# A change to a kernel

A Trainium2 kernel in raw Bass. Each change is traced through the code before it is run; then its result is given, and at the end why.

## The inputs

From the reference program:

~~~python
D_MODEL = 1024
BATCH = 1
SEQ = 1024
DEPTH = 1
SSM_GROUP = 16
SSM_STATE = 64
SSM_WIDTH = D_MODEL // 2
SSM_GROUPS = SSM_WIDTH // SSM_GROUP
HEAD_DIM = 64
ATTN_PATTERNS = ((128, 1), (512, 4), (2048, 16))
N_PATTERNS = len(ATTN_PATTERNS)
HEADS_PER_PATTERN = (D_MODEL // 2) // HEAD_DIM
N_ATTN_HEADS = N_PATTERNS * HEADS_PER_PATTERN
ATTN_WIDTH = N_ATTN_HEADS * HEAD_DIM
ATTN_OUT = HEADS_PER_PATTERN * HEAD_DIM
BLOCK = 128
N_IN = SSM_WIDTH + 3 * ATTN_WIDTH + 2 * D_MODEL
D_FF = 2816
CONV_WIDTH = 3
EPS = 1e-6
kernel_name = "hybrid_s5_dilated_attn_convffn"
_drawn_inputs = setup_inputs
def setup_inputs(seed: int = 0) -> dict:
    key = jax.random.key(seed)
    ks = jax.random.split(key, 24)
    f32 = jnp.float32
    def nrm(k, shape, scale):
        return jax.random.normal(k, shape, f32) * scale
    gp = (DEPTH, SSM_GROUPS, SSM_STATE)
    return {
        'x': nrm(ks[0], (BATCH, SEQ, D_MODEL), 1.0),
        'norm_mix_g': 1.0 + nrm(ks[1], (DEPTH, D_MODEL), 0.02),
        'w_in': nrm(ks[2], (DEPTH, D_MODEL, N_IN), D_MODEL ** -0.5),
        'ssm_lambda_re': -0.5 * jnp.exp(nrm(ks[3], gp, 0.05)),
        'ssm_lambda_im': jnp.broadcast_to(jnp.pi * jnp.arange(SSM_STATE, dtype=f32), gp) + nrm(ks[4], gp, 0.01),
        'ssm_log_dt': jax.random.uniform(ks[5], (DEPTH, SSM_GROUPS), f32, math.log(1e-3), math.log(1e-1)),
        'ssm_b_re': nrm(ks[6], (DEPTH, SSM_GROUPS, SSM_STATE, SSM_GROUP), (2 * SSM_GROUP) ** -0.5),
        'ssm_b_im': nrm(ks[7], (DEPTH, SSM_GROUPS, SSM_STATE, SSM_GROUP), (2 * SSM_GROUP) ** -0.5),
        'ssm_c_re': nrm(ks[8], (DEPTH, SSM_GROUPS, SSM_GROUP, SSM_STATE), SSM_STATE ** -0.5),
        'ssm_c_im': nrm(ks[9], (DEPTH, SSM_GROUPS, SSM_GROUP, SSM_STATE), SSM_STATE ** -0.5),
        'ssm_d': nrm(ks[10], (DEPTH, SSM_WIDTH), 1.0),
        'glu_w_val': nrm(ks[11], (DEPTH, SSM_WIDTH, D_MODEL), SSM_WIDTH ** -0.5),
        'glu_w_gate': nrm(ks[12], (DEPTH, SSM_WIDTH, D_MODEL), SSM_WIDTH ** -0.5),
        'q_norm_g': 1.0 + nrm(ks[13], (DEPTH, HEAD_DIM), 0.02),
        'k_norm_g': 1.0 + nrm(ks[14], (DEPTH, HEAD_DIM), 0.02),
        'w_attn_up': nrm(ks[15], (DEPTH, ATTN_OUT, D_MODEL), ATTN_OUT ** -0.5),
        'w_out': nrm(ks[16], (DEPTH, D_MODEL, D_MODEL), D_MODEL ** -0.5),
        'norm_ffn_g': 1.0 + nrm(ks[17], (DEPTH, D_MODEL), 0.02),
        'ffn_w_gate': nrm(ks[18], (DEPTH, D_MODEL, D_FF), D_MODEL ** -0.5),
        'ffn_w_up': nrm(ks[19], (DEPTH, D_MODEL, D_FF), D_MODEL ** -0.5),
        'ffn_conv_w': nrm(ks[20], (DEPTH, CONV_WIDTH, D_FF), CONV_WIDTH ** -0.5),
        'ffn_conv_b': nrm(ks[21], (DEPTH, D_FF), 0.01),
        'ffn_w_down': nrm(ks[22], (DEPTH, D_FF, D_MODEL), D_FF ** -0.5),
    }
def setup_inputs(seed=0):
    import zlib
    import numpy as np
    out = dict(_drawn_inputs(seed))
    spreads = {}
    factors = {'norm_mix_g': 6.747,
     'ssm_lambda_re': 8.0,
     'ssm_lambda_im': 2.804,
     'ssm_log_dt': 2.904,
     'ssm_b_re': 3.929,
     'ssm_b_im': 3.977,
     'ssm_c_re': 3.93,
     'ssm_c_im': 4.009,
     'q_norm_g': 8.0,
     'k_norm_g': 8.0,
     'norm_ffn_g': 3.701,
     'ffn_conv_b': 8.0}
    for name, (base, spread) in spreads.items():
        noise = np.random.default_rng([zlib.crc32(name.encode()), seed]).standard_normal(out[name].shape)
        drawn = base * np.exp(spread * noise) if base else spread * noise
        out[name] = __import__('jax').numpy.asarray(drawn.astype(out[name].dtype))
    for name, factor in factors.items():
        out[name] = (out[name] * factor).astype(out[name].dtype)
    return out
~~~

## The kernel

This version passes the check below. Parts that the changes do not touch are left out, as marked.

~~~python
from contextlib import ExitStack
import numpy as np
import concourse.bass as bass
from concourse import mybir
F32 = mybir.dt.float32
F32R = mybir.dt.float32r
ALU = mybir.AluOpType
ACT = mybir.ActivationFunctionType
P = 128
T = 1024
D = 1024
KC = D // P
HT = 512
DH = 64
HEADS = 8
HP = HEADS // 2
DIL = (1, 4, 16)
# ... lines 18 to 65 left out
def bass_hybrid_block(nc, xT, wblocks, wup, masks, consts, gmix, gffn, gqk, lam, bmat, cmat, dsk, cw, smallc, out):
    ctx = ExitStack()
    with ctx:
# ... lines 69 to 84 left out
        ident, blk_ones, ones = cst_s[:, 0], cst_s[:, 1], cst_s[:, 2]
# ... lines 86 to 133 left out
        with ExitStack() as s:
            sb = tensors(s)
            qkv_t = [[sb(f"{x}{g}", [P, T]) for x in ("qn", "kn", "vv")] for g in range(2)]
            sp = sb("sp", [P, 4, 2, 256])
            ptr = sb("ptr", [P, 2, HT])
            vt = sb("vt", [P, T])
            qkv_t.append([sb(f"{x}2", [P, T]) for x in ("qn", "kn", "vv")])
            qn, kn = ([t[i] for t in qkv_t] for i in range(2))
            vv = [t[2][:].rearrange("p (c d) -> p c d", d=P) for t in qkv_t]
# ... lines 143 to 150 left out
        with ExitStack() as s:
# ... lines 152 to 157 left out
            sd = sb("sd", [P, 2, 2, 8])
            utmp = sb("utmp", [P, CH, NCH])
            seed_t = sb("seed_t", [P, T])
            st_t = sb("st_t", [P, P])
# ... lines 162 to 248 left out
        negm, den = sd[:, 0], sd[:, 1]
        LAST = 3 * HP - 1
        bank = [ctx.enter_context(nc.psum_tensor(f"bank{i}", [P, HT], F32)) for i in range(8)]
        b_proj, b_nb, b_s, b_t, b_o = bank[0:2], bank[2], bank[3:5], bank[5], bank[6:8]
# ... lines 253 to 263 left out
        pev, sq_done, ss_done, rn_done, nrm_done = (sem(x) for x in ("pev", "sq_done", "ss_done", "rn_done", "nrm_done"))
        vt_done, vev_done = sem("vt_done"), sem("vev_done")
        s_done, smx_done, exp_done, t_done, tev, pv_done = (sem(x) for x in ("s_done", "smx_done", "exp_done", "t_done", "tev", "pv_done"))
        mask_in = [sem(f"mask_in{g}") for g in range(NPAT)]
        st_copied, st_out, new_in, wgt_in, wgt_exp, wgt_done, wgt_out = (
            sem(x) for x in ("st_copied", "st_out", "new_in", "wgt_in", "wgt_exp", "wgt_done", "wgt_out"))
        o_raw = sem("o_raw")
        mt_done, d_read, ab_in, merged = (sem(x) for x in ("mt_done", "d_read", "ab_in", "merged"))
# ... lines 272 to 283 left out
        t2_done, kt_ev, ln_done = sem("t2_done"), sem("kt_ev"), sem("ln_done")
# ... lines 285 to 312 left out
            return {I_A11: w[:, 0, 0:HT], I_A12: w[:, 0, HT:], "A21": w[:, 1, 0:HT], I_A22: w[:, 1, HT:],
                    I_S1: st[:, S_1], I_S2: st[:, S_2], I_S4: st[:, S_4], I_S3: st[:, S_3]}
        def conv_w(f2, p):
            return cws[:].rearrange("p (a b) c -> p b a c", b=2)[:, p, f2, :]
        def dbank(q, m):
            return bank[(3, 4, 5, 6) [m] if q % 2 == 0 else (7, 0, 1, 2)[m]][:]
        def down_weight(t):
            q, c = divmod(t, NK)
            if q in (M_1, M_2, M_4):
                rows = wblocks[116 + c + (NK if q != M_1 else 0)]
            else:
                rows = wsum_scr[0 if q in (M_6, M_7) else 1, c]
            return half(rows, 1 if q in (M_4, M_7, M_5) else 0)
        def b_part(c, k, h):
            return half(ff[:, c + NK * k, :], h)
        def down_act(t):
            q, c = divmod(t, NK)
            return b_part(c, *{M_1: (0, 0), M_2: (1, 0), M_6: (0, 0), M_7: (0, 1), M_5: (0, 1), M_4: (1, 0), M_3: (1, 1)}[q])
        def x1_part(d, m, h):
            return half((x1a, x1b)[d][:, m, :], h)
        def half(ap, h):
            return ap[:, h * HT:(h + 1) * HT]
        def by_residue(ap, g, h):
            dil = DIL[g]
            n = T // dil
            return ap.rearrange("p (r i) -> p i r", r=dil)[:, h * n // 2:(h + 1) * n // 2, :]
        def natural(ap, g, h):
            dil = DIL[g]
            v = ap.rearrange("p (i r) -> p r i", r=dil)
            return half(ap, h).rearrange("p (r i) -> p r i", r=1) if dil == 1 else v[:, h * dil // 2:(h + 1) * dil // 2, :]
        def in_chunk(ap, g):
            return ap[0:2 * KC].rearrange("p (r k) -> p k r", r=DIL[g])
        def by_token(ap, g):
            return ap[0:2 * KC].rearrange("p (k r) -> p k r", r=DIL[g])
        def merge_no(hp, ag):
            return 2 * hp + ag - 1
        def split2(ap, g):
            dil = DIL[g]
# ... lines 351 to 356 stand in the diff
                b = B_ALOOP + 10 * hp
                slot(3 * hp + 1, 1, b, 3 * hp, 0, hp)
                slot(3 * hp + 2, 2, b + 3, 3 * hp + 1, 1, hp)
                ublock(hp, b + 6)
                slot(3 * hp + 3, 0, b + 7, 3 * hp + 2, 2, hp)
            last = 3 * (HP - 1)
            slot(last + 1, 1, B_AEND, last, 0, HP - 1)
            slot(last + 2, 2, B_AEND + 3, last + 1, 1, HP - 1)
            slot(None, None, None, last + 2, 2, HP - 1)
        block = ctx.enter_context(nc.Block())
        @block.sync
        def _(sp_):
            def load(n, src, par, cols=1024, first=False):
                if not first:
                    sp_.wait_ge(lo_done, n - 1)
                sp_.dma_start(raw[par][:, 0:cols], src).then_inc(loaded[par], 16)
            sp_.dma_start(lam_s[:], lam).then_inc(lam_in, 16)
            sp_.dma_start(small[:], smallc).then_inc(small_in, 16)
            sp_.dma_start(gm[:], gmix).then_inc(gm_in, 16)
            for k in range(KC):
                if k < 2:
                    load(k, wblocks[k], k, first=True)
                sp_.dma_start(x0[:, k, :], xT[k]).then_inc(x_in[k], 16)
            for g in range(NPAT):
                sp_.dma_start(mask[g][:], masks[g, 0]).then_inc(mask_in[g], 16)
            load(2, wblocks[2], 0)
            def save_u(hp):
                sp_.wait_ge(pev, 20 * hp + 20)
                sp_.dma_start(u_scr.rearrange("(q c) t -> q c t", c=P)[hp],
                              utmp[:].rearrange("p j k -> p (j k)")).then_inc(u_out, 16)
            def load_bc(it):
                sp_.dma_start(b_in[:], bmat.rearrange("p a (b g) c -> b p a g c", g=GB)[it]).then_inc(bc_in, 16)
                sp_.dma_start(c_in[:], cmat.rearrange("p a (b g) c -> b p a g c", g=GB)[it]).then_inc(bc_in, 16)
            def load_uu(it):
                for n in range(CH):
                    sp_.dma_start(uu[GC * n:GC * (n + 1)],
                                  u_scr.rearrange("(b g c) (j k) -> j b c g k", g=GB, c=GC, k=NCH)[CH - 1 - n, it]).then_inc(u_in, 16)
            def load_rt(it):
# ... lines 395 to 397 left out
            def spread(a, hp, ag):
                sp_.wait_ge(st_copied, a + 1)
                if a:
                    sp_.wait_ge(new_in, 64 * a)
                sp_.dma_start(stat_scr.rearrange("i x (s q) -> (i x s) q", q=P), st_t[0:32, :]).then_inc(st_out, 16)
# ... lines 403 to 412 left out
            def weights(m):
# ... lines 414 to 419 left out
                for x in range(2):
                    sp_.dma_start(ab[DH * x:DH * (x + 1)], wgt_scr[:, x].unsqueeze(0).broadcast_to([DH, 2, T])).then_inc(ab_in, 16)
# ... lines 422 to 450 left out
            sp_.wait_ge(pv_done, 8 * 11)
# ... lines 452 to 457 left out
            sp_.wait_ge(nrm_done, 4 * 12)
# ... lines 459 to 584 left out
            def load_ff(g, rows, h=None):
                for f in rows:
                    x, y = ff[:, f, :], ff_scr[f]
                    if h is not None:
# ... lines 589 to 644 left out
        def _(pool):
# ... lines 646 to 658 left out
            def ssm_powers():
# ... lines 660 to 666 left out
                for u in range(2):
                    r, g = slice(NST * u, NST * (u + 1)), slice(NGROUP // 2 * u, NGROUP // 2 * (u + 1))
# ... lines 669 to 692 left out
            def ssm_signs():
                for dst, src, f in ((g_b, ei, -1.0), (g_c, ei, sgn), (g_d, er, -1.0)):
                    last = pool.tensor_scalar(dst[:].rearrange("p g n -> p n g"), src[:], f, None, ALU.mult)
# ... lines 696 to 720 left out
            def c_table(it, dst, x, y, lo_, n, done):
# ... lines 722 to 724 left out
                chain.link(pool.tensor_tensor(dst[:], cr, c0, ALU.mult))
                chain.link(pool.tensor_tensor(ttmp[:, :, 0:n], ci, c1, ALU.mult))
                chain.link(pool.tensor_tensor(dst[:], dst[:], ttmp[:, :, 0:n], ALU.add))
# ... lines 728 to 732 left out
            def qk_scale(n, g, b, gi):
                pool.wait_ge(rn_done, 4 * n + gi + 1)
                pool.wait_ge(pev, 2 * (b + gi // 2) + gi % 2 + 1)
                dst = by_residue((qn if gi < 2 else kn)[g][:, :], g, gi % 2)
                src = rn[:, gi % 2, :].rearrange("p (i r) -> p i r", r=DIL[g])
                pool.tensor_tensor(dst, dst, src, ALU.mult).then_inc(nrm_done, 1)
# ... lines 739 to 759 left out
            def rescale(a, ag, hp, h):
                nm = natural(num[:, :], ag, h)
                if ag == 1:
                    pool.wait_ge(d_read, 2 * a + 1)
# ... lines 764 to 767 left out
            def weigh(a, ag, hp, h):
                nm = natural(num[:, :], ag, h)
                pool.wait_ge(d_read, 2 * a + h + 2)
                pool.tensor_tensor(nm, nm, split2(t_num[:, h, :], ag), ALU.add).then_inc(merged, 1)
            def slot(n, g, b, a, ag, hp):
                par0 = {0: 0, 1: 1, 2: 0}.get(g)
                for j in range(12):
                    if n is not None and j % 4 == 0:
                        k = j // 4 + 1
                        lo(b + k, (par0 + k) % 2)
                    if n is not None and j in (4, 6, 8, 10):
# ... lines 779 to 791 left out
                    if n is None and j == 0:
# ... lines 793 to 795 left out
                    if n is None and j == 4:
                        lo(B_E1 + 1, 1)
                if n is None:
# ... lines 799 to 885 left out
        def _(pe):
# ... lines 887 to 898 left out
            def sum_squares(n, gi):
                pe.wait_ge(sql_done, 4 * n + gi + 1)
                nc.tensor.matmul(b_nb[:], ones_r[:], sqh[:, gi % 2, :], start=True, stop=False)
                nc.tensor.matmul(b_nb[:], ones_r[:], sql[:], start=False, stop=True).then_inc(ss_done, 1)
            def first():
                pe.wait_ge(cst_in, 16)
                for i in range(NWARM):
                    nc.tensor.matmul(b_o[1][:, 0:2 * P], ident, cst_s[:, 1:3], start=True, stop=True)
                for k in range(KC + LAG):
# ... lines 908 to 918 left out
                    if c >= 0:
                        for h in range(2):
                            last = mm3(b_s[h][:], 1, cols, [c], hhi, hlo, h, c == 0, c == KC - 1)
                            if c == KC - 1:
                                last.then_inc(groups, 1)
                    if k == KC - 1:
                        pe.wait_ge(xadd_done, KC - 1)
                        for h, bk in enumerate((b_t, b_nb)):
# ... lines 927 to 929 left out
                for i in range(4):
                    h, part = i // 2, i % 2
                    last = mm3(b_o[h][:], 0, cols, range(4 * part, 4 * part + 4), hhi, hlo, h, part == 0, part == 1)
                    if part:
                        last.then_inc(groups, 1)
                    if i:
                        pe.wait_ge(ln_done, i)
                    sum_squares(0, i)
            def ublock(hp, n):
                ready(n)
                for h in range(2):
                    pe.wait_ge(pev, 2 * n + h - 1)
                    mm3(b_proj[h][:], 1, cols, range(KC), hhi, hlo, h, True, True).then_inc(groups, 1)
            def quarter(n, par, i):
                h, part = i // 2, i % 2
                if part == 0:
                    if h == 0:
                        ready(n)
                    pe.wait_ge(pev, 2 * n + h - 1)
                last = mm3(b_proj[h][:], par, cols, range(4 * part, 4 * part + 4), hhi, hlo, h, part == 0, part == 1)
                if part == 1:
                    last.then_inc(groups, 1)
            def slot(n, g, b, a, ag, hp):
                par0 = {0: 0, 1: 1, 2: 0}.get(g)
                for j in range(12):
                    if n is None and j < 4:
                        quarter(B_U3, 1, j)
                    if n is None and j in GB0_STEPS:
                        quarter(B_E1, 0, GB0_STEPS.index(j))
                    if n is not None:
                        blk, h, part = j // 4, j // 2 % 2, j % 2
                        if part == 0:
                            if h == 0:
                                ready(b + blk)
                            pe.wait_ge(pev, 2 * (b + blk) + h - 1)
                        last = mm3(b_proj[h][:], (par0 + blk) % 2, cols, range(4 * part, 4 * part + 4), hhi, hlo, h,
                                   part == 0, part == 1)
                        if part == 1:
                            last.then_inc(groups, 1)
# ... lines 969 to 976 stand in the diff
                                pe.wait_ge(vev_done, 2 * a + 1)
                            for c in range(4):
                                last = nc.tensor.transpose(b_nb[:, c * P:(c + 1) * P], vt[:, (4 * j + c) * P:(4 * j + c + 1) * P], ident)
                            last.then_inc(vt_done, 1)
                    if n is not None and j in (3, 5, 7, 9):
# ... lines 982 to 1035 stand in the diff
            def tables(it, first=False):
                pe.wait_ge(tb_done, it + 1)
                if not first:
                    pe.wait_ge(y_ev, 2 * it)
                for sub in range(2):
                    for q4 in range(4):
                        gl = 4 * sub + q4
                        last = nc.tensor.transpose(bank[4 + sub][:, q4 * P:(q4 + 1) * P], tb[:, gl].rearrange("p n c -> p (n c)"), ident)
                    last.then_inc(tr_done, 1)
            def taps(it):
                pe.wait_ge(gt_done, it + 1)
                for sub in range(2):
                    for q4 in range(4):
                        gl = 4 * sub + q4
                        last = nc.tensor.matmul(bank[6 + sub][0:GC, q4 * P:(q4 + 1) * P], tb[:, gl, 0, :],
                                                gg[:, gl, 0:CH].rearrange("p n c -> p (n c)"), start=True, stop=True)
                last.then_inc(kt_done, 1)
            def chunk_inputs(it):
                pe.wait_ge(w1_done, 2 * it + 2)
                pe.wait_ge(kt_ev, it + 1)
                pe.wait_ge(u_in, 16 * CH * (it + 1))
                for sub in range(2):
                    for q4 in range(4):
                        gl = 4 * sub + q4
                        nc.tensor.matmul(bank[4 + 2 * sub][:, q4 * P:(q4 + 1) * P], w1[:, gl], uu[:, gl], start=True, stop=True)
                        last = nc.tensor.matmul(bank[5 + 2 * sub][:, q4 * P:(q4 + 1) * P], w1p[:, gl], uu[:, gl], start=True, stop=True)
                    last.then_inc(v_done, 1)
            def chunk_outputs(it):
                pe.wait_ge(state_done, it + 1)
                pe.wait_ge(m_in, 16 * CH * (it + 1))
                pe.wait_ge(gp_done, it + 1)
                for sub in range(2):
                    for q4 in range(4):
                        gl = 4 * sub + q4
                        ps = bank[4 + sub][:, q4 * P:(q4 + 1) * P]
                        nc.tensor.matmul(ps, mm_[:, gl], uu[:, gl], start=True, stop=False)
                        nc.tensor.matmul(ps, gg[:, gl, 1:].rearrange("p n c -> p (n c)"), ww[:, gl], start=False, stop=False)
                        last = nc.tensor.matmul(ps, gp[:, gl].rearrange("p n c -> p (n c)"), wt[:, gl], start=False, stop=True)
                    last.then_inc(y_done, 1)
            def gate(m, par, h, part, bk=None):
                if part == 0 and not bk:
                    pe.wait_ge(gpre, 2 * m + h - 1)
                last = mm3((bk or bank[h])[:], par, cols, range(4 * part, 4 * part + 4), hhi, hlo, h, part == 0, part == 1)
                if part:
                    last.then_inc(groups, 1)
            def up(m, par, h):
                pe.wait_ge(zb_done, 2 * m + h + 1)
                mm3(bank[2 + h][:], par, cols, range(HP), ohi, olo, h, True, True).then_inc(groups, 1)
            def e1(it, outputs=False):
                for p in range(2):
                    m, n = 2 * it + p, B_E1 + 4 * it + 2 * p
                    ready(n)
                    gate(m, 0, 0, 0)
                    if p == 0:
                        if outputs:
                            chunk_outputs(it - 1)
                        tables(it)
                    gate(m, 0, 0, 1)
                    gate(m, 0, 1, 0)
                    if p == 0:
                        taps(it)
                    gate(m, 0, 1, 1)
                    (chunk_inputs, chunk_outputs)[p](it)
                    ready(n + 1)
# ... lines 1100 to 1106 stand in the diff
            tables(0, first=True)
            gate(1, 1, 1, 0)
            gate(1, 1, 1, 1)
            pe.wait_ge(o_raw, 2)
            taps(0)
            chunk_inputs(0)
            ready(B_E1 + 2)
            for k in range(HP):
                pe.wait_ge(osplit, k + 1)
                for h in range(2):
                    if k == 0:
                        pe.wait_ge(zb_done, h + 1)
                        if h:
                            pe.wait_ge(gpre, 2 * 1 + 1)
                    last = mm3(bank[2 + h][:], 0, cols, [k], ohi, olo, h, k == 0, k == HP - 1)
                    if k == HP - 1:
                        last.then_inc(groups, 1)
            ready(B_E1 + 3)
            up(1, 1, 0)
            up(1, 1, 1)
            e1(1, outputs=True)
            e1(2)
            e1(3)
            for m in range(KC):
                ready(B_E2 + m)
                for h in range(2):
                    pe.wait_ge(gpre, 2 * KC + 2 * m + h - 1)
                    mm3(bank[h][:], m % 2, cols, range(KC), hhi, hlo, h, True, True).then_inc(groups, 1)
            pe.wait_ge(zb_done, 2 * KC + 2)
            for m in range(KC):
                ready(B_VG + m)
                for w in range(2):
                    for h in range(2):
                        pe.wait_ge(t2_done, 2 * m + h + 1)
                        for k in range(HP):
                            if m == w == h == 0:
                                pe.wait_ge(ysplit, k + 1)
                            last = mm3(bank[2 + 2 * w + h][:], m % 2, lambda k: (4 * w + k) * P, [k], yhi, ylo, h, k == 0, k == HP - 1)
# ... lines 1145 to 1196 left out
            def product(i, u, x):
                pe.wait_ge(lo_p, SLOTS * u + i)
                a, b = piece[i]
                for c in range(KC // 2):
                    r = slice(c * P, (c + 1) * P)
# ... lines 1202 to 1238 left out
            def down_free(q, m):
                if q == M_1 and m == 1:
                    pe.wait_ge(copied, NU)
                elif q == M_1 and m == 2:
                    pe.wait_ge(cdone, SUMS * (NU - 1) + N_G0)
                elif q == M_1 and m == 3:
                    pe.wait_ge(cdone, SUMS * (NU - 1) + N_U2)
                elif q == M_2 and m == 0:
                    pe.wait_ge(ff_done, 2 * NF + 4)
                elif q == M_3:
                    pe.wait_ge(down_snap, m + 1)
                elif q > M_3:
                    pe.wait_ge(down_read, 4 * (q - M_6) + m + 1)
            def down_tile_mm(t, m):
                q, c = divmod(t, NK)
                r, ps = slice(m * P, (m + 1) * P), dbank(q, m)
# ... lines 1255 to 1278 left out
        def _(act):
# ... lines 1280 to 1292 left out
            for k in range(KC):
                act.wait_ge(x_in[k], 16)
                act.activation(hhi[:, k, :], x0[:, k, :], ACT.Copy, scale=gm[:, k:k + 1]).then_inc(hhi_done, 1)
# ... lines 1296 to 1300 left out
            for dst, src in ((gf, gffn), (dsk_s, dsk)):
                act.dma_start(dst[:], src).then_inc(const_in, 16)
# ... lines 1303 to 1308 left out
            def square(n, g, b, gi):
                act.wait_ge(pev, 2 * (b + gi // 2) + gi % 2 + 1)
                if gi >= 2:
                    act.wait_ge(ss_done, 4 * n + gi - 1)
                x = by_residue((qn if gi < 2 else kn)[g][:, :], g, gi % 2)
                act.activation(sqh[:, gi % 2, :].rearrange("p (i r) -> p i r", r=DIL[g]), x, ACT.Square)
                act.activation(sq[:, gi % 2, :].rearrange("p (i r) -> p i r", r=DIL[g]), x, ACT.Square).then_inc(sq_done, 1)
            def rnorm(n, gi, free):
                act.wait_ge(ss_done, 4 * n + gi + 1)
                if free:
                    act.wait_ge(nrm_done, 4 * n + gi - 1)
                act.activation(rn[:, gi % 2, :], b_nb[:], ACT.Ln, scale=1.0 / DH, bias=epsc).then_inc(ln_done, 1)
                act.wait_ge(ln_done, 4 * n + gi + 1)
                if gi >= 2:
                    act.activation(rn[:, gi % 2, :], rn[:, gi % 2, :], ACT.Exp, scale=-0.5).then_inc(rn_done, 1)
                    return
                act.activation(rn[:, gi % 2, :], rn[:, gi % 2, :], ACT.Exp, scale=-0.5).then_inc(rq_done, 1)
                act.wait_ge(rq_done, 2 * n + gi + 1)
                act.activation(rn[:, gi % 2, :], rn[:, gi % 2, :], ACT.Copy, scale=gq[:, 0:1]).then_inc(rn_done, 1)
            def first():
                act.wait_ge(gqk_done, 1)
                for n in range(1, 9):
                    last = act.activation(mg[:, n], pr[:, 1], ACT.Exp, scale=float(n))
                last.then_inc(prep_a, 1)
                rms(rs0, (b_t, b_nb), 0)
                square(0, 0, 0, 0)
                for gi in range(4):
                    if gi < 3:
                        square(0, 0, 0, gi + 1)
                    rnorm(0, gi, gi >= 2)
            def ublock(hp, n):
                pass
            def weights_exp(hp, ag):
                act.wait_ge(wgt_in, merge_no(hp, ag) + 1)
                act.activation(wgt[0:2 * KC], wgt[0:2 * KC], ACT.Exp).then_inc(wgt_exp, 1)
            def slot(n, g, b, a, ag, hp):
                for j in range(12):
                    if a and ag != 1 and j == 0:
# ... lines 1347 to 1362 stand in the diff
                        act.wait_ge(smx_done, 4 * a + j // 2 + 1)
                        for s_ in (j, j + 1):
                            s0 = keys(ag, s_)
                            for x in range(2):
                                last = act.activation(sp[:, s_ % 4, x, s0:], sp[:, s_ % 4, x, s0:], ACT.Exp,
                                                      bias=negm[:, x, s_:s_ + 1], accum_out=den[:, x, s_:s_ + 1])
                            last.then_inc(exp_done, 1)
                    if a is not None and j == 8 and hp < HP - 1:
                        act.dma_start(mask[ag][:], masks[ag, hp + 1]).then_inc(mask_in[ag], 16)
                    if n is None and j in (9, 11):
                        h = j // 11
                        act.wait_ge(pv_done, 8 * a + 4 * h + 4)
                        act.wait_ge(merged, 2 * merge_no(hp, ag) + h + 1)
                        act.activation(t_num[:, h, :], b_o[h][:], ACT.Copy).then_inc(o_raw, 1)
                if n is None:
                    weights_exp(hp, ag)
            stage_a(act, first, slot, ublock)
            def sigmoid_b(it, p, h):
                act.wait_ge(gpre, 4 * it + 2 * p + h + 1)
                act.activation(half(zb[p][:], h), half(zb[p][:], h), ACT.Sigmoid).then_inc(sg_done, 1)
            def e1(it, first=False, last=False):
                if first:
                    act.wait_ge(u_out, 16 * HP + 1)
                else:
                    act.wait_ge(y_out, 16 * CH * it)
                for sub in range(2):
                    act.wait_ge(tr_done, 2 * it + sub + 1)
                    v = bank[4 + sub][:].rearrange("p (g s) -> p g s", s=P)
                    r = slice(4 * sub, 4 * sub + 4)
                    act.activation(w1[:, r], v, ACT.Copy)
                    act.activation(w1p[:, r, 0:NST], v[:, :, NST:], ACT.Copy)
                    act.activation(w1p[:, r, NST:], v[:, :, 0:NST], ACT.Copy, scale=-1.0).then_inc(w1_done, 1)
                if not first:
                    sigmoid_b(it, 0, 0)
                act.wait_ge(kt_done, it + 1)
                act.activation(kt[:, 0:4], bank[6][0:GC, :].rearrange("p (g s) -> p g s", s=P), ACT.Copy)
                act.activation(kt[:, 4:8], bank[7][0:GC, :].rearrange("p (g s) -> p g s", s=P), ACT.Copy).then_inc(kt_ev, 1)
                if not first:
# ... lines 1401 to 1412 left out
                for h in range(2):
# ... lines 1414 to 1417 left out
                    for sub in range(2):
                        act.wait_ge(y_done, 2 * it + sub + 1)
                        act.activation(w1p[:, 4 * sub:4 * sub + 4], bank[4 + sub][:].rearrange("p (g s) -> p g s", s=P),
                                       ACT.Copy).then_inc(y_ev, 1)
# ... lines 1422 to 1425 left out
            def o_hi(q):
                act.wait_ge(*((o_in[q], 16) if q < HP - 1 else (merged, 4 * HP + 2)))
                act.activation(ohi[:, q, :], o_st[:, q % 2, :] if q < HP - 1 else num[:], ACT.Copy).then_inc(ohi_done, 1)
# ... lines 1429 to 1437 left out
            for q in range(HP):
# ... lines 1439 to 1444 left out
                act.activation(yhi[:, q, :], gt[:, q % 2, :], ACT.Copy).then_inc(ysplit_hi, 1)
            def z_hi(k):
                act.wait_ge(z_done, 2 * k + 4)
                act.activation(hhi[:, k, :], zt[:, k, :], ACT.Copy).then_inc(zs_hi, 1)
# ... lines 1449 to 1461 left out
            for k in range(KC):
                act.wait_ge(x1_done, 2 * k + 2 + 4)
                act.activation(quarter_of(k, 0), x1[:, k % XR, :].rearrange("p (h t) -> p h t", h=2), ACT.Copy,
# ... lines 1465 to 1469 left out
            def t_scale(c):
                act.wait_ge(t_in[c % 2], 32 * (c // 2 + 1))
                for i in range(2):
                    x = tbuf[c % 2][:, i, :]
                    last = act.activation(x, x, ACT.Copy, scale=gf[:, c + 4 * i:c + 4 * i + 1])
                last.then_inc(tsc_done, 1)
            def t_hi(c):
                act.wait_ge(groups, G_G)
                act.wait_ge(tadd_done, c + 1)
                act.activation(thi[:, :, c, :], tbuf[c % 2][:].rearrange("p i (h t) -> p (i h) t", h=2), ACT.Copy).then_inc(thi_done, 1)
# ... lines 1480 to 1486 left out
            def cast(i, u_par):
                act.activation(piece[i][0], weights(u_par)[i], ACT.Copy).then_inc(hi_p, 1)
            def copy(dst, i):
                act.activation(dst, pbank(i), ACT.Copy).then_inc(copied, 1)
            def down_weight_hi(t):
# ... lines 1492 to 1494 left out
                act.activation(dwhi[:, t % RING, :], dw_raw[:, t % RING, :], ACT.Copy).then_inc(dw_hi, 1)
            def down_act_hi(t):
# ... lines 1497 to 1504 left out
                act.activation(dahi[:, t % RING, :], down_act(t), ACT.Copy).then_inc(da_hi, 1)
            def snap(m):
                act.wait_ge(*((down_tile, m + 1) if m < 3 else (down_used, NK)))
                act.activation(s17[:, m, :], dbank(M_1, m), ACT.Copy).then_inc(down_snap, 1)
# ... lines 1509 to 1581 left out
        def _(dve):
# ... lines 1583 to 1586 left out
            def hi(n, par, cols=1024, need=None):
                dve.wait_ge(loaded[par], 16 * ring_use(n, par))
                if need is not None:
# ... lines 1590 to 1595 left out
            dve.sem_inc(d_read, 1)
# ... lines 1597 to 1622 left out
            V.tensor_scalar(gq[:, 0:1], gq[:, 0:1], gq[:, 1:2], DH ** -0.5, ALU.mult, ALU.mult).then_inc(gqk_done, 1)
# ... lines 1624 to 1672 left out
            def merge_psum(a, ag, hp, h):
                dve.wait_ge(pv_done, 8 * a + 4 * h + 4)
                if ag == 0:
                    if h == 0:
                        dve.wait_ge(pool_dma, 16 * (hp + 1))
                    V.tensor_copy(natural(num[:, :], ag, h), split2(b_o[h][:], ag)).then_inc(d_read, 1)
# ... lines 1679 to 1686 left out
                TT(weighed, weighed if a == LAST else split2(b_o[h][:], ag), natural(ab[:, 1, :], ag, h), ALU.mult).then_inc(d_read, 1)
# ... lines 1688 to 1692 left out
            def evict(g, b, gi, ps):
                dve.wait_ge(groups, 2 * (b + gi // 2) + gi % 2 + 1)
                dst = (qn[g], kn[g], vt)[gi // 2]
                src, rs = (x.rearrange("p (i r) -> p i r", r=DIL[g]) for x in (ps[:], half(rs0[:], gi % 2)))
                TT(by_residue(dst[:, :], g, gi % 2), src, rs, ALU.mult).then_inc(pev, 1)
            def square_lo(n, gi):
                dve.wait_ge(sq_done, 4 * n + gi + 1)
                if n or gi:
                    dve.wait_ge(ss_done, 4 * n + gi)
                TT(sql[:], sq[:, gi % 2, :], sqh[:, gi % 2, :].bitcast(F32), ALU.subtract).then_inc(sql_done, 1)
            def first():
                dve.wait_ge(cst_in, 16)
                V.tensor_copy(ones_r[:], blk_ones).then_inc(ones_done, 1)
                dve.wait_ge(rs_done, 2)
                evict(0, 0, 0, b_proj[0])
                evict(0, 0, 1, b_proj[1])
                hi(3, 1, need=4)
                evict(0, 0, 2, b_s[0])
                evict(0, 0, 3, b_s[1])
                square_lo(0, 0)
                evict(0, 0, 4, b_o[0])
                square_lo(0, 1)
                square_lo(0, 2)
                evict(0, 0, 5, b_o[1])
                square_lo(0, 3)
                dve.wait_ge(const_in, 16 * 2)
            def slot(n, g, b, a, ag, hp):
                par0 = {0: 0, 1: 1, 2: 0}.get(g)
                for j in range(12):
                    if n is not None and j % 4 == 0 and (j or a is None):
                        k = j // 4
                        hi(b + k + 1, (par0 + k + 1) % 2, need=2 * (b + k))
                    if n is not None and a is not None and j == 1:
                        evict(g, b, 0, b_proj[0])
                    if n is not None and j in (2, 4, 6, 8):
                        square_lo(n, j // 2 - 1)
                    if a is not None and j < 2:
                        dve.wait_ge(vt_done, 2 * a + j + 1)
                        V.tensor_copy(vv[ag][:, 4 * j:4 * j + 4, :].rearrange("p c d -> p (c d)"), b_nb[:]).then_inc(vev_done, 1)
                    if a and ag != 1 and j == 0:
                        merge_max(a - 1, (ag + 2) % 3, hp - (ag == 0))
                    if a is not None and j in (0, 2, 4, 6):
                        if j == 0:
                            dve.wait_ge(mask_in[ag], 16 * (hp + 1))
                            if a:
                                dve.wait_ge(mt_done, a)
                        dve.wait_ge(s_done, 4 * a + j // 2 + 1)
                        dve.sem_inc(waits, 1)
                        dve.wait_ge(h_lo, KC)
                        for s_ in (j, j + 1):
                            s0 = keys(ag, s_)
                            for x in range(2):
                                last = V.tensor_tensor_reduce(out=sp[:, s_ % 4, x, s0:], in0=b_s[x][:, 256 * (s_ % 2) + s0:256 * (s_ % 2) + 256],
                                                              in1=mask[ag][:, x, s0:], scale=1.0, scalar=-3e38, op0=ALU.add, op1=ALU.max,
                                                              accum_out=mx[:, s_ % 2, x:x + 1])
                        link(last)
                        V.tensor_scalar(negm[:, :, j:j + 2].rearrange("p x s -> p s x"), mx[:], -1.0, None, ALU.mult).then_inc(smx_done, 1)
                    if a and ag != 1 and j == 0:
                        merge_sum(a - 1, (ag + 2) % 3, hp - (ag == 0))
                    if n is not None and j % 2 and (j > 1 or a is None):
                        evict(g, b, j // 2, b_proj[j // 2 % 2])
                    if n is not None and a is not None and j == 1:
                        hi(b + 1, (par0 + 1) % 2, need=2 * b)
                    if a and j in (3, 5):
                        merge_psum(a - 1, (ag + 2) % 3, hp - (ag == 0), j // 5)
                    if n is None and j == 0:
                        hi(B_E1, 0, need=2 * B_U3)
                    if n is None and j in (2, 4):
                        evict_u(hp, B_U3, j // 2 - 1)
                    if n is None and j == 4:
                        hi(B_E1 + 1, 1, need=2 * B_E1)
                    if g == 2 and j == 11 and hp < HP - 1:
                        hi(b + 4, 0, need=2 * (b + 3))
                    if n is None and j == 11:
                        merge_max(a, ag, hp)
                        merge_sum(a, ag, hp)
                    if n is None and j >= 10:
                        gate_in(0, 0, j - 10)
                if n is None:
                    hi(B_E1 + 2, 0, HT, need=2 * (B_E1 + 1))
                    for q in range(HP - 1):
                        if q == 2:
                            gate_in(0, 1, 0, bank[3])
                            for h in range(2):
                                merge_psum(a, ag, hp, h)
                            gate_in(0, 1, 1)
                            hi(B_E1 + 3, 1, HT, need=2 * (B_E1 + 2))
                        dve.wait_ge(ohi_done, q + 1)
# ... lines 1781 to 1793 left out
            def rotate(it, subs=range(2)):
                dve.wait_ge(rt_in, 32 * (it + 1))
                for sub in subs:
                    dve.wait_ge(v_done, 2 * it + sub + 1)
                    r = slice(4 * sub, 4 * sub + 4)
# ... lines 1799 to 2032 left out
            def scaled(dst, src, d, h, m):
                if m == 0:
                    dve.wait_ge(x1r_in[2 * d + h], 16 + 64)
                dve.wait_ge(down_read, 16 if src is s_2 else 12)
                link(TT(dst[:, m, :], src[:, m, :], half(rs1[:], h), ALU.mult))
                link(TT(dst[:, m, :], dst[:, m, :], x1_part(d, m, h), ALU.add))
# ... lines 2039 to 2113 left out
def kernel(**inputs):
# ... lines 2115 to 2118 left out
    aw = NPAT * HEADS * DH
# ... lines 2120 to 2147 left out
    blk = np.kron(np.eye(2, dtype=np.float32), np.ones((DH, DH), np.float32))
# ... lines 2149 to 2175 left out
~~~

## The check

Each version is built for the chip and then run in the instruction-level simulator with its race detector on. The run must end, and the outputs must be finite and agree with the reference within bounds. A version can fail by a data race, a semaphore race, a deadlock, NaN or inf, wrong values, a read of memory that it has not written, or a refusal by the build. The simulator fills memory that was never written with NaN and refuses most reads of bytes that still belong to an earlier tile.

## Change 1, to the kernel above

~~~diff
--- before.py
+++ after.py
@@ -351,6 +351,8 @@
             return ap.rearrange("p (r i) -> p r i", r=1 if dil == 1 else dil // 2)
         def keys(g, s):
             return 0 if (g == 0 and s > 0) or (g == 1 and s % 2) else P
+        def pt_bank(s):
+            return b_t if s % 2 == 0 else b_nb if s < 4 else b_s[1]
         def stage_a(eng, first, slot, ublock):
             first()
             for hp in range(HP - 1):
@@ -969,8 +971,6 @@
                     if a is not None:
                         if j in (0, 1):
                             if j == 0:
-                                if a:
-                                    pe.wait_ge(st_copied, a)
                                 pe.wait_ge(ln_done, 4 * a + 4)
                                 pe.wait_ge(pev, vgroups(ag, hp))
                             else:
@@ -982,54 +982,80 @@
                         gi = (j - 3) // 2
                         if gi == 0:
                             pe.wait_ge(vev_done, 2 * a + 2)
-                        elif gi == 3:
-                            pe.wait_ge(st_copied, a + 1)
                         else:
                             pe.wait_ge(ln_done, 4 * n + gi)
+                            if gi < 3:
+                                pe.wait_ge(tev, 8 * a + 2 * gi)
                         sum_squares(n, gi)
                     if a is not None:
+                        if j == 6:
+                            p_times_v(a, ag, 0)
+                        if j in (4, 6):
+                            p_transposed(n, a, ag, j - 4)
                         if j in (0, 2, 4, 6):
-                            if j == 0:
-                                pe.wait_ge(nrm_done, 4 * a + 4)
-                            else:
-                                pe.wait_ge(smx_done, 4 * a + j // 2)
-                            for s_ in (j, j + 1):
-                                s0 = keys(ag, s_)
-                                for x in range(2):
-                                    r = slice(DH * x, DH * (x + 1))
-                                    last = nc.tensor.matmul(b_s[x][:, 256 * (s_ % 2) + s0:256 * (s_ % 2) + 256],
-                                                            qn[ag][r, s_ * P:(s_ + 1) * P],
-                                                            kn[ag][r, (s_ - 1) * P + s0:(s_ + 1) * P], start=True, stop=True)
-                            last.then_inc(s_done, 1)
-                        if j in (4, 6, 8, 10):
-                            for s_ in (j - 4, j - 3):
-                                if s_ == 0:
-                                    pe.wait_ge(vev_done, 2 * a + 2)
-                                if a and s_ % 4 == 0:
-                                    pe.wait_ge(d_read, 2 * a + s_ // 4)
-                                pe.wait_ge(tev, 8 * a + s_ + 1)
-                                k0 = keys(ag, s_) // P
-                                for x in range(2):
-                                    r = slice(DH * x, DH * (x + 1))
-                                    for kb in range(k0, 2):
-                                        c = (2 * x + kb) * P
-                                        last = nc.tensor.matmul(b_o[s_ // 4][r, (s_ % 4) * P:(s_ % 4 + 1) * P], vv[ag][:, s_ - 1 + kb, r],
-                                                                ptr[:, s_ % 2, c:c + P], start=kb == k0, stop=kb == 1)
-                                last.then_inc(pv_done, 1)
-                        if 2 <= j < 10:
-                            s_ = j - 2
-                            pe.wait_ge(exp_done, 8 * a + s_ + 1)
-                            if a or s_:
-                                pe.wait_ge(tev, 8 * a + s_)
-                            for x in range(2):
-                                for kb in range(keys(ag, s_) // P, 2):
-                                    c = (2 * x + kb) * P
-                                    last = nc.tensor.transpose(b_t[:, c:c + P], sp[:, s_ % 4, x, kb * P:(kb + 1) * P], ident)
-                            last.then_inc(t_done, 1)
-                    if a is not None and j == 8:
-                        pe.wait_ge(exp_done, 8 * a + 8)
-                        pe.wait_ge(ln_done, 4 * n + 3 if n is not None else 48)
-                        nc.tensor.transpose(b_nb[0:32, 0:P], sd[:].rearrange("p i x s -> p (i x s)"), ident).then_inc(mt_done, 1)
+                            scores(a, ag, j)
+                        if j in (4, 6):
+                            if j == 6:
+                                p_times_v(a, ag, 1)
+                            p_transposed(n, a, ag, j - 3)
+                        if j in (8, 10):
+                            p_times_v(a, ag, j - 6)
+                            p_transposed(n, a, ag, j - 4)
+                            p_times_v(a, ag, j - 5)
+                            p_transposed(n, a, ag, j - 3)
+                        if j == 8:
+                            pe.wait_ge(exp_done, 8 * a + 8)
+                            nc.tensor.transpose(b_s[0][0:32, 0:P], sd[:].rearrange("p i x s -> p (i x s)"), ident).then_inc(mt_done, 1)
+                        if j == 11:
+                            p_times_v(a, ag, 6)
+                            p_times_v(a, ag, 7)
+            def scores(a, ag, j):
+                if j == 0:
+                    pe.wait_ge(nrm_done, 4 * a + 4)
+                    if a:
+                        pe.wait_ge(st_copied, a)
+                        pe.wait_ge(tev, 8 * a)
+                else:
+                    pe.wait_ge(smx_done, 4 * a + j // 2)
+                for s_ in (j, j + 1):
+                    s0 = keys(ag, s_)
+                    for x in range(2):
+                        r = slice(DH * x, DH * (x + 1))
+                        last = nc.tensor.matmul(b_s[x][:, 256 * (s_ % 2) + s0:256 * (s_ % 2) + 256],
+                                                qn[ag][r, s_ * P:(s_ + 1) * P],
+                                                kn[ag][r, (s_ - 1) * P + s0:(s_ + 1) * P], start=True, stop=True)
+                last.then_inc(s_done, 1)
+            def p_transposed(n, a, ag, s_):
+                pe.wait_ge(exp_done, 8 * a + s_ + 1)
+                if s_ == 1:
+                    pe.wait_ge(vev_done, 2 * a + 2)
+                if s_ in (1, 3) and n is not None:
+                    pe.wait_ge(ln_done, 4 * n + s_ // 2 + 1)
+                elif s_ == 5:
+                    pe.wait_ge(smx_done, 4 * a + 4)
+                if s_ > 1:
+                    pe.wait_ge(tev, 8 * a + s_ - 1)
+                elif a and s_ == 0:
+                    pe.wait_ge(tev, 8 * a)
+                for x in range(2):
+                    for kb in range(keys(ag, s_) // P, 2):
+                        c = (2 * x + kb) * P
+                        last = nc.tensor.transpose(pt_bank(s_)[:, c:c + P], sp[:, s_ % 4, x, kb * P:(kb + 1) * P], ident)
+                last.then_inc(t_done, 1)
+            def p_times_v(a, ag, s_):
+                if s_ == 0:
+                    pe.wait_ge(vev_done, 2 * a + 2)
+                if a and s_ % 4 == 0:
+                    pe.wait_ge(d_read, 2 * a + s_ // 4)
+                pe.wait_ge(tev, 8 * a + s_ + 1)
+                k0 = keys(ag, s_) // P
+                for x in range(2):
+                    r = slice(DH * x, DH * (x + 1))
+                    for kb in range(k0, 2):
+                        c = (2 * x + kb) * P
+                        last = nc.tensor.matmul(b_o[s_ // 4][r, (s_ % 4) * P:(s_ % 4 + 1) * P], vv[ag][:, s_ - 1 + kb, r],
+                                                ptr[:, s_ % 2, c:c + P], start=kb == k0, stop=kb == 1)
+                last.then_inc(pv_done, 1)
             def vgroups(ag, hp):
                 return 20 * hp + {0: 6, 1: 12, 2: 18}[ag]
             stage_a(pe, first, slot, ublock)
@@ -1100,7 +1126,7 @@
                     up(m, 1, 0)
                     up(m, 1, 1)
             ready(B_E1 + 1)
-            pe.wait_ge(smx_done, 4 * 12)
+            pe.wait_ge(st_copied, 12)
             gate(1, 1, 0, 0, bank[3])
             gate(1, 1, 0, 1, bank[3])
             pe.wait_ge(tev, 8 * 12)
@@ -1347,16 +1373,16 @@
                         weights_exp(hp - (ag == 0), (ag + 2) % 3)
                     if n is not None and j % 2 and j < 8:
                         square(n, g, b, j // 2)
-                    if a is not None and 2 <= j < 10:
-                        s_ = j - 2
-                        act.wait_ge(t_done, 8 * a + s_ + 1)
-                        src, dst = (x.rearrange("p (h q) -> p h q", h=2)[:, :, keys(ag, s_):] for x in (b_t[:], ptr[:, s_ % 2, :]))
-                        act.activation(dst, src, ACT.Copy).then_inc(tev, 1)
+                    if a is not None and j in (4, 6, 8, 10):
+                        for s_ in (j - 4, j - 3):
+                            act.wait_ge(t_done, 8 * a + s_ + 1)
+                            src, dst = (x.rearrange("p (h q) -> p h q", h=2)[:, :, keys(ag, s_):] for x in (pt_bank(s_)[:], ptr[:, s_ % 2, :]))
+                            act.activation(dst, src, ACT.Copy).then_inc(tev, 1)
                     if a is not None and j == 8:
                         act.wait_ge(mt_done, a + 1)
                         if a:
                             act.wait_ge(st_out, 16 * a)
-                        act.activation(st_t[0:32, :], b_nb[0:32, 0:P], ACT.Copy).then_inc(st_copied, 1)
+                        act.activation(st_t[0:32, :], b_s[0][0:32, 0:P], ACT.Copy).then_inc(st_copied, 1)
                     if n is not None and j in (3, 5, 7, 9):
                         rnorm(n, (j - 3) // 2, True)
                     if a is not None and j in (0, 2, 4, 6):
~~~

### Trace

1. The hunks in order.
 - Helper: new `pt_bank(s)`: even s uses `b_t` (bank 5), s = 1, 3 use `b_nb` (bank 2), s = 5, 7 use `b_s[1]` (bank 4).
 - PE slot, j = 0: the wait `st_copied >= a` before the V transposes into `b_nb` goes.
 - PE slot, `sum_squares`: gi = 3 now waits `ln_done`, and gi = 1, 2 also wait `tev >= 8a + 2gi`.
 - PE slot, body: scores, P transposes and PV become helpers with a new order. The `sd` transpose goes to `b_s[0]`, and `scores` at j = 0 waits `st_copied` and `tev`.
 - PE tail: gate into `bank[3]` waits `st_copied >= 12` instead of `smx_done >= 48`.
 - ACT slot: `ptr` copies run in pairs at j = 4, 6, 8, 10 from `pt_bank(s_)`, and `st_t` is copied from `b_s[0]`.

2. `b_nb` at j = 0. The old occupant `sd` has left, so the dropped `st_copied` wait protects nothing there. The new occupants are s = 1, 3 of slot a-1. PE passed `p_times_v(a-1, ag, 7)`, which waits `tev >= 8(a-1)+8`, so ACT has copied them. `ln_done >= 4a+4` covers the norms. Closed.

3. `b_nb` within a slot with n present:
 - j = 3 writes gi = 0.
 - j = 4 transposes s = 1 after `ln_done >= 4n+1`.
 - j = 5 writes gi = 1 after `tev >= 8a+2`, so s = 1 has been copied.
 - j = 6 transposes s = 3 after `ln_done >= 4n+2`.
 - j = 7 writes gi = 2 after `tev >= 8a+4`.
 - j = 9 writes gi = 3 after `ln_done >= 4n+3`.

 With n None, s = 1 waits `vev_done >= 2a+2`, and s = 3 waits `tev >= 8a+2`. Every reuse of the bank is held.

4. `b_t` and `b_s[1]`. s = 0 waits `tev >= 8a`; s = 2, 4, 6 wait `tev >= 8a+1`, `8a+3`, `8a+5`, which is the previous even block copied. s = 5 waits `smx_done >= 4a+4`, after DVE's last read of the scores; s = 7 waits `tev >= 8a+6`, so s = 5 has been copied. The next slot's `scores` at j = 0 waits `tev >= 8(a+1)`. The `sd` transpose into `b_s[0]` follows the same `smx_done >= 4a+4` on the PE queue, and the next scores wait `st_copied`. The bank conflicts close.

5. `ptr[:, s_ % 2]`. ACT copies s after `t_done`, and the transposes sit behind the PV of s-2: j = 6 runs PV 0, transpose 2, scores, PV 1, transpose 3; j = 8 runs PV 2, transpose 4, PV 3, transpose 5. Matmuls complete in program order, as the Trainium skill's tensor engine page states, so `t_done` of s implies PV of s-2 has finished. Slot a+1's s = 0 follows PV 6 and 7 at j = 11. Closed.

6. Is there a wait cycle? PE j = 4 needs `exp_done` 8a+1 and 8a+2 (ACT j = 0), `smx_done >= 4a+2` (DVE j = 2) and `ln_done >= 4n+1` (ACT j = 3). ACT j = 4 then needs `t_done` 8a+2. PE j = 5 needs `tev` 8a+2, from ACT j = 4. PE j = 6 needs `smx_done` 4a+3, and DVE j = 4 needs only `s_done` 4a+3, already posted at PE j = 4. PE j = 8 needs `exp_done` up to 8a+8, which ACT gives at j = 6. PV 0 needs `d_read >= 2a`: the initial increment gives 1 and each merge gives 2, so `merge_psum(a-1)` at h = 0, DVE j = 3, gives 2a. PV 4 at j = 10 needs 2a+1, from DVE j = 5. No cycle appears.

7. `sp` has four slots, `sp[:, s_ % 4]`. The writer is DVE: `V.tensor_tensor_reduce(out=sp[:, s_ % 4, x, s0:], ...)` for s = j, j+1. The readers are ACT's in-place Exp and the PE transpose `sp[:, s_ % 4, x, kb * P:(kb + 1) * P]`. The question is whether s = 5, written at DVE j = 4 into `sp[:, 1]`, can meet the transpose of s = 1, which reads `sp[:, 1]`.
 - In the old PE order, transposes 0 and 1 were issued at j = 2 and 3, before scores j = 4. DVE's `s_done >= 4a+3` therefore implied that both transposes were complete.
 - In the new order at j = 4, `p_transposed(n, a, ag, 0)` comes first, then `scores(a, ag, 4)` with `last.then_inc(s_done, 1)`, then `p_transposed(n, a, ag, 1)`.
 - For a = 0, scores 4 raises `s_done` to 3. DVE passes `dve.wait_ge(s_done, 3)`, writes s = 4 into `sp[:, 0]` (covered, since transpose 0 was issued earlier), then s = 5 into `sp[:, 1]`. Transpose 1 is issued after that increment, so nothing in `s_done` covers it.

8. Other DVE waits that might cover transpose 1, meaning a wait for `t_done` 2 or `tev` 2 by any route. At j = 4 DVE has `hi` (`loaded`, and `need` on the projection counts), `square_lo(n, 1)` (`sq_done` 4n+2, `ss_done` 4n+1), `s_done`, and `h_lo >= KC`. `sq_done` 4n+2 comes from ACT's square at j = 3, before the `tev` copies. `ss_done` 4n+1 comes from PE j = 3. The j = 3 items, `evict` and `merge_psum(a-1)`, concern this slot's earlier projection and the previous slot. `link` is not printed, but it is given DVE's own instruction after the writes. None of the printed waits reaches transpose 1. In the other direction, transpose 1 waits `exp_done` 8a+2, `vev_done`, `ln_done` 4n+1, all independent of DVE's s = 5 write. The two accesses are unordered.

9. The window is real: transpose 1 may stall on `ln_done >= 4n+1` after scores has already released DVE. The overlap is also exact: `keys(ag, 5)` is 0 for ag 0 and 1, and 128 for ag 2, so DVE's columns always include those of kb = 1, which the transpose reads.

10. The same at j = 6: scores 6 posts `s_done` 4a+4, then PV 1 waits `tev` 8a+2 and transpose 3 reads `sp[:, 3]` after `ln_done` 4n+2. DVE j = 6 writes s = 7 into `sp[:, 3]` on `s_done` alone. At j = 0 and j = 2 of the next slot, transposes 4 to 7 were all issued before its scores, so those two trips are held.

11. The tail: `st_copied >= 12` implies the `sd` transpose and ACT's read of `bank[3]`, which followed `smx_done` 48. Closed.

12. Weighing: the banks, `ptr` and the semaphore counts hold. The forecast is a data race on `sp`, between DVE's write of s = 5 and PE's transpose of s = 1 in the first attention slot, repeated for s = 7 against s = 3. Wrong attention values could follow, but the missing order is met first and exists on every schedule.

Verdict before the run: it fails with a data race (chance of passing: 5 in 100).

### Result

The version failed with a data race.

~~~text
RaceCondition: Single-core race (core 0)
WRITE(sp) without proper synchronization with prior op READ(sp) which is PE instruction #247, but this WRITE is only synchronized with PE instructions through #246.
Prior Instruction I-2658 :  PE Matmult wait:S[ln_done]>=5 out=[dt.float32@bank2_set:[[512, 128], [1, 128]]] in=[dt.float32@cst_s_set:[[384, 128], [1, 128]], dt.float32@sp_set+512:[[2048, 128], [1, 128]]] start_tensor_calc=True stop_tensor_calc=True is_transpose=True tile_size=(128, 128) tile_position=(0, 0) 
Current Instruction I-11915 : DVE TENSOR_TENSOR_REDUCE_ADD_MAX out=[dt.float32@sp_set+512:[[2048, 128], [1, 256]], dt.float32@mx_set+2:[[4, 128], [1, 1]]] in=[dt.float32@bank3_set+256:[[512, 128], [1, 256]], dt.float32@mask0_set:[[512, 128], [1, 256]], -300000000000000000000000000000000000000, 1] isa_opcode=174 verify=True op_name=TENSOR_TENSOR_REDUCE_ADD_MAX rd1_en=True subdim=0 shape=CustomDveShape.TTSS imm2=0.0 row=1 perf_max=0 stateful=False 
~~~

## Trying a fix

Step 7 found this fault. The message's DVE write at `sp_set+512` is s = 5 into `sp[:, 1]`, and PE #247, waiting `ln_done` >= 5, is transpose 1; DVE's waits reach only #246. Step 10's s = 7 against transpose 3 needs the same order, through `t_done`.

~~~diff
--- before.py
+++ after.py
@@ -1763,4 +1763,6 @@
                             if a:
                                 dve.wait_ge(mt_done, a)
+                        if j > 2:
+                            dve.wait_ge(t_done, 8 * a + j - 2)
                         dve.wait_ge(s_done, 4 * a + j // 2 + 1)
                         dve.sem_inc(waits, 1)
~~~

At j = 4 and 6 DVE waits for `t_done` 8a+2 and 8a+4, so transposes 0 to 3 have read `sp` before s = 4 to 7 overwrite it. Those transposes need only DVE work placed earlier: `square_lo` precedes the new wait and `smx_done` 4a+3 comes from j = 4. No cycle shows in the printed lines. Left-out tail code, which might have relied on the old PE order, is the remaining risk. Chance of passing: 84 in 100.

The patched version passed the check.

The pass confirms that the two `t_done` waits remove the reported race and add no cycle in the simulator; the patched version was not run on a chip. The patch cures the fault and keeps the new PE order. It also holds more than it must: DVE's writes of s = 4 and s = 6, which `s_done` already ordered after transposes 0 and 2, now wait for transposes 1 and 3 too. The wait at j = 6 was not tested alone.

## Why change 1 failed

The rule comes from the code and the message: before DVE reuses a slot of `sp[:, s_ % 4]`, some wait of DVE must cover PE's last read of it. In the original kernel, transposes 0 and 1 were issued at j = 2 and 3, before the j = 4 scores, so `s_done` covered both. A chip is exposed too: the Trainium skill's overview calls unsynchronized concurrent access a real hazard.

The trace in hindsight. The forecast was right. Step 7 decided it: it found `scores` between transposes 0 and 1, and named the exact pair of the message. Step 8 found no printed DVE wait that reaches transpose 1, and step 9 named the `ln_done` stall that could hold it back.

Step 6's sentence that DVE j = 4 needs only `s_done` 4a+3 is false: step 8 lists the waits of `hi` and `square_lo(n, 1)` and `h_lo` there too. Step 10's "on `s_done` alone" leaves out `square_lo(n, 2)` and `h_lo` in the same way, though neither reaches transpose 3. Step 7's "The writer is DVE" is incomplete: ACT's in-place Exp writes `sp` as well, between DVE's write and the transpose. Step 8 leans on `link`, whose body is left out; the message settles that doubt for the pair.

The second pair, s = 7 against transpose 3 in step 10, is not named by the message, and no run tested it alone; the patched version orders it with `t_done` 8a+4 at j = 6. The pass also supports the closures of steps 2 to 6 and 11 in the simulator.

To carry over. When instructions are reordered on one engine, list every consumer of each semaphore increment and check which earlier reads it covered: a buffer reuse on another engine may have relied on a read that now comes after the increment.
